# A change to a kernel

A Trainium2 kernel in raw Bass. Each change is traced through the code before it is run; then its result is given, and at the end why.

## The inputs

From the reference program:

~~~python
D_MODEL = 1024
BATCH = 1
SEQ = 512
DEPTH = 1
D_MIX = D_MODEL
GLA_HEADS = 4
GLA_DV = D_MIX // 2 // GLA_HEADS
GLA_DK = GLA_DV // 2
GLA_LOWRANK = 16
GLA_TAU = 16.0
GLA_CHUNK = 64
SWA_HEADS = 8
SWA_KV_HEADS = 2
SWA_HD = (D_MIX - GLA_HEADS * GLA_DV) // SWA_HEADS
SWA_WINDOW = 128
D_FF = 2816
CONV_K = 3
EPS = 1e-6
GLA_Q = GLA_HEADS * GLA_DK
GLA_K = GLA_HEADS * GLA_DK
GLA_V = GLA_HEADS * GLA_DV
GLA_R = GLA_HEADS * GLA_DV
SWA_Q = SWA_HEADS * SWA_HD
SWA_K = SWA_KV_HEADS * SWA_HD
SWA_V = SWA_KV_HEADS * SWA_HD
SPLITS = (GLA_Q, GLA_K, GLA_V, GLA_R, GLA_LOWRANK, SWA_Q, SWA_K, SWA_V)
P_IN = sum(SPLITS)
DEPTH_2 = 2
N_MIXERS = 3
HEAD_DIM = 64
BLOCK = 128
D_FF_2 = 4 * D_MODEL
A_HEADS = D_MODEL // HEAD_DIM
A_GROUPS = ((128, 1, 6), (512, 4, 5), (2048, 16, 5))
B_HEADS = D_MODEL // (2 * HEAD_DIM)
C_HEADS = D_MODEL // HEAD_DIM
C_KV_HEADS = 4
C_GROUP = C_HEADS // C_KV_HEADS
GRID_W = 64
ROPE_THETA = 10000.0
AXIS_ROPE_DIM = HEAD_DIM // 2
def setup_inputs(seed=0):
    out = dict(first_inputs(seed))
    for name, value in second_inputs(seed + 1).items():
        if name != "x":
            out[name + "_2"] = value
    return out
def setup_inputs(seed=0):
    import zlib
    import numpy as np
    out = dict(_drawn_inputs(seed))
    spreads = {}
    factors = {'mix_norm': 3.506,
     'b_alpha': 3.941,
     'gla_norm': 7.061,
     'q_norm': 8.0,
     'k_norm': 8.0,
     'sinks': 17.351,
     'ffn_norm': 4.826,
     'conv_b': 4.433,
     'norm_mix_g_2': 5.208,
     'norm_final_g_2': 8.303,
     'b_lambda_2': 4.96,
     'b_subln_g_2': 64.0,
     'norm_mlp_g_2': 8.0}
    for name, (base, spread) in spreads.items():
        noise = np.random.default_rng([zlib.crc32(name.encode()), seed]).standard_normal(out[name].shape)
        drawn = base * np.exp(spread * noise) if base else spread * noise
        out[name] = __import__('jax').numpy.asarray(drawn.astype(out[name].dtype))
    for name, factor in factors.items():
        out[name] = (out[name] * factor).astype(out[name].dtype)
    return out
~~~

## The kernel

This version passes the check below. Parts that the changes do not touch are left out, as marked.

~~~python
import math
from contextlib import ExitStack
import numpy as np
import concourse.bass as bass
from concourse import mybir
F32 = mybir.dt.float32
F32R = mybir.dt.float32r
ALU = mybir.AluOpType
ACT = mybir.ActivationFunctionType
P = 128
S = 512
D = 1024
KD = D // P
NQ = S // P
# ... lines 15 to 20 left out
PAIRS = 8
NEAR = 3
DIL = 4
CHUNK = 64
NCH = S // CHUNK
GH = 4
# ... lines 27 to 30 left out
N_IN = 18
# ... lines 32 to 34 left out
T_IN = 0
T_OUT = T_IN + N_IN
T_MLP1 = T_OUT + N_OUT
T_QKV = [0, 0]
T_WO = [0, 0]
T_MLP2 = [0, 0]
T_DOWN1 = T_MLP1 + N_UP1
_t = T_DOWN1 + N_DOWN1
for _l in range(2):
    T_QKV[_l] = _t
    T_WO[_l] = _t + 3 * PAIRS
    T_MLP2[_l] = T_WO[_l] + KD
    _t = T_MLP2[_l] + 2 * NF2
# ... lines 48 to 59 stand in the diff
IN_AT = {z: t for t, z in enumerate(IN_ORDER)}
SWN_TILES = [Z_SK, Z_SQ, Z_SQ + 1, Z_SQ + 2, Z_SQ + 3]
SWA_AT = 4
TURNS = [Z_SV, "kd0", "kd1", Z_GV, Z_GV + 1, Z_GV + 2, Z_GV + 3]
# ... lines 64 to 77 left out
for _name, _w in [("ident", P), ("flip", P), ("mean_d", P), ("mean_128", P), ("mean_64", P), ("gla_mask", P), ("reset", S)]:
    _ccols[_name] = (_n, _n + _w)
# ... lines 80 to 86 stand in the diff
        def sem(name):
            return ctx.enter_context(nc.semaphore(name))
        lse15 = sb("lse15", [P, 2, NQ, 15])
        small = sb("small", [P, 128])
        grp = sb("grp", [P, 6, NQ, 3])
# ... lines 92 to 96 left out
        xn_hi = sb("xn_hi", [P, KD, S], F32R)
# ... lines 98 to 101 left out
        with nc.sbuf_tensor("ff_space", [P, 2 * KD, S], F32) as early_space:
            with nc.sbuf_tensor("z", [P, N_IN, S], F32) as z, nc.sbuf_tensor("qkv", [P, 2, 3, S], F32) as qkv, \
                    nc.sbuf_tensor("prob", [P, 2, 2, S], F32) as prob, \
                    nc.sbuf_tensor("v_tok", [P, 2, 2, NQ, P], F32) as v_tok:
# ... lines 106 to 109 left out
        tmp = sb("tmp", [P, 4, S])
# ... lines 111 to 118 left out
        ff_hi, ff_lo, zr = arena[:, 0:KD], arena[:, KD:2 * KD], arena[:, 2 * KD:2 * KD + N_IN]
# ... lines 120 to 123 left out
        oT = z[:, 0:KD, :]
        pT = z[:, KD:2 * KD, :].rearrange("p (h k) s -> p h k s", h=2)
        banks = [ctx.enter_context(nc.psum_tensor(f"bank{i}", [P, S], F32)) for i in range(8)]
        G = banks[0:2]
        SC = banks[2:4]
        TR = banks[4:6]
        OB = banks[6]
        MB = banks[7]
        UP = banks[0:4]
        def pcol(name, a=0, b=None):
            s, e = _cols[name]
            return par[:, s + a:(e if b is None else s + b)]
        def ccol(name):
            s, e = _ccols[name]
            return con[:, s:e]
# ... lines 139 to 147 left out
        tile_done = sem("tile_done")
        evac = [sem(f"evac{i}") for i in range(2)]
        x_in_done = [sem(f"x_in{i}") for i in range(len(X_PARTS))]
        const_ready, acc_zero = sem("const_ready"), sem("acc_zero")
        sq_ready, acc_done, ss_done = sem("sq_ready"), sem("acc_done"), sem("ss_done")
# ... lines 153 to 171 left out
        up_done, up_scaled, down_done = sem("up_done"), sem("up_scaled"), sem("down_done")
        out_half = sem("out_half")
# ... lines 174 to 184 stand in the diff
        qk_high, qk_low = sem("qk_high"), sem("qk_low")
        pt_low, v_high = sem("pt_low"), sem("v_high")
# ... lines 187 to 212 left out
        def near(p):
            return p < NEAR
# ... lines 215 to 233 left out
        swa_v = v_tok[:, 0, 0]
        swn_y, swn_a, swn_b = (small[:, a:a + 8] for a in (24, 32, 40))
        neg_sinks = small[:, 56:64]
        acc = tmp[:, 2]
# ... lines 238 to 254 stand in the diff
            def load(m, p_, first=False):
                if not first:
                    sp.wait_ge(lo_ready, 2 * m + p_ - 1)
                if isinstance(m, int):
                    src = weights[2 * m + p_]
                else:
                    src = weights[bass.ds(2 * m + p_, 1)].rearrange("o p c -> (o p) c")
                sp.dma_start(stage[:, p_].rearrange("p k c -> p (k c)"), src).then_inc(stage_full[p_], 16)
            def loads(t0, t1):
                with sp.Fori(t0 // 2, t1 // 2) as m:
                    for p_ in range(2):
                        load(m, p_)
# ... lines 267 to 294 left out
            sp.dma_start(bucket, buckets).then_inc(buckets_in, 16)
# ... lines 296 to 302 left out
            sp.wait_ge(tables_saved, 48)
            sp.wait_ge(swa.maxed, 8 * 4)
            for l, core in enumerate((dil, dif)):
                if l == 1:
# ... lines 307 to 322 stand in the diff
            sp.wait_ge(out_sent, 16 * KD)
        @block.gpsimd
        def _(pool):
            def split_lo(m, p_):
                pool.wait_ge(hi_ready, 2 * m + p_ + 1)
                pool.wait_ge(tile_done, 2 * m + p_ - 1)
# ... lines 329 to 343 left out
            def split_t(t):
                split_lo((T_QKV[1] + t) // 2, t % 2)
# ... lines 346 to 373 left out
        def _(pe):
            skip = [0]
# ... lines 376 to 420 left out
            def tiles(t0, t1, hi, lo, nk=KD, ready=None, n=None):
                if ready is not None:
                    tile(t0 // 2, 0, hi, lo, nk, ready)
                    if n is not None:
                        norm(n)
                    tile(t0 // 2, 1, hi, lo, nk)
                    t0 += 2
                with pe.Fori(t0 // 2, t1 // 2) as m:
                    for p_ in range(2):
                        tile(m, p_, hi, lo, nk)
# ... lines 431 to 761 left out
            def segment(T, t, a, b):
                for j in range(a // 24, (b + 23) // 24):
                    dense(T, t + j, max(a - 24 * j, 0), min(b - 24 * j, 24))
            def layer_a():
                c, T = dil, T_QKV[0]
                E = T // 2 - skip[0]
                def run(p, a, b):
                    segment(T, 3 * p + 2, a, b)
# ... lines 770 to 782 left out
                def score_far(p):
                    projected(p, 1)
                    pe.wait_ge(c.maxed, 8 * p)
                    for n in range(NQ):
                        cols = slice(n * P, (n + 1) * P)
# ... lines 788 to 791 left out
                def turn_p(p, n):
# ... lines 793 to 800 left out
                def turn_far(p):
                    pe.wait_ge(c.copied, far_steps(p))
                    for h in range(2):
                        pe.wait_ge(c.scaled, far_steps(p) + h + 1)
                        for n in range(NQ):
                            mm = pe.transpose(TR[h][:, n * P:(n + 1) * P], far_prob[:, p % 2, h, n], ccol("flip"))
                        mm.then_inc(c.turned, 1)
                def turn_v(p):
                    projected(p, 2)
                    if p:
                        pe.wait_ge(c.v_ready, p)
                    for n in range(NQ):
                        mm = pe.transpose(MB[:, n * P:(n + 1) * P], qkv[:, p % 2, 2, n * P:(n + 1) * P], ident)
                    mm.then_inc(c.vt_done, 1)
                def value(p):
                    pe.wait_ge(c.copied, 8 * (p + 1) if near(p) else far_steps(p + 1))
                    pe.wait_ge(c.v_ready, p + 1)
                    if p:
                        pe.wait_ge(c.o_read, p)
                    for n in range(NQ):
                        a, b = c.ranges(p, n) if near(p) else (n, n + 1)
                        cols = slice(n * P, (n + 1) * P)
# ... lines 823 to 834 stand in the diff
                run(0, 0, 18)
                score(0, 0)
# ... lines 837 to 846 left out
                for p in range(1, NEAR):
                    score(p, 0)
                    run(p, 0, 18)
                    turn_p(p - 1, 3)
# ... lines 851 to 938 stand in the diff
                def run(p, a, b):
                    segment(T, 3 * p + 2, a, b)
                def score(p, n):
                    u = p % 2
                    if 4 * p + n >= 2:
                        pe.wait_ge(c.maxed, 8 * p + 2 * n - 2)
# ... lines 945 to 953 left out
                def turn_p(p, n):
# ... lines 955 to 962 left out
                def turn_v(p):
                    t = 3 * p + 4 if p < PAIRS - 1 else B_V
                    pe.wait_ge(evac[t % 2], E + t // 2 + 1)
                    if p:
                        pe.wait_ge(post_t, p)
                    for n in range(NQ):
                        mm = pe.transpose(OB[:, n * P:(n + 1) * P], qkv[:, p % 2, 2, n * P:(n + 1) * P], ident)
                    mm.then_inc(c.vt_done, 1)
                def value(p):
                    pe.wait_ge(pt_low, 4 * p + 4)
                    pe.wait_ge(c.v_ready, p + 1)
                    for i, (va, pa) in enumerate(((0, 0), (1, 0), (0, 1))):
                        for k in range(NQ):
                            mm = pe.matmul(OB[:], v_split[:, p % 2, va, k], pT_split[:, pa, k], start=(i == 0 and k == 0),
                                           stop=(i == 2 and k == NQ - 1))
                    mm.then_inc(c.o_done, 1)
# ... lines 979 to 988 left out
                def out_first(d):
                    out_part(T + 3 * PAIRS, E + 12, d, 0)
# ... lines 991 to 1023 left out
                pe.wait_ge(post_lo, PAIRS + 4)
# ... lines 1025 to 1028 left out
                value(p - 1)
                dense(T, B_V, 22, 24)
                turn_p(p, 0)
                out_first(0)
# ... lines 1033 to 1040 stand in the diff
                turn_p(p, 3)
                out_first(4)
                value(p)
                out_first(5)
# ... lines 1045 to 1047 left out
                pe.wait_ge(post_lo, 2 * PAIRS - 1)
                out_part(T + 3 * PAIRS, E + 12, 0, 1, [4, 5, 6])
                out_part(T + 3 * PAIRS, E + 12, 1, 1, [4, 5, 6])
                pe.wait_ge(post_lo, 2 * PAIRS)
# ... lines 1052 to 1072 left out
        def _(act):
            skip = [0]
# ... lines 1075 to 1090 left out
            def splits_x(t0, name):
# ... lines 1092 to 1285 left out
            with act.Fori(0, NF1 // 2) as i:
                for j in range(2):
# ... lines 1288 to 1298 left out
                    act.activation(f1_hi[:, bass.ds(2 * i + j, 1)].rearrange("p o s -> p (o s)"), UP[2 * j][:],
                                   ACT.Copy).then_inc(ffh_ready, 1)
            load_exp_and_ln()
            n_split = 2
            for d in range(KD):
# ... lines 1304 to 1307 left out
                act.wait_ge(evac[d % 2], T_MLP1 // 2 + WO_HALVES + d // 2 + 1)
                act.activation(xn_hi[:, d], x[:, d], ACT.Copy, scale=pcol("mix2a", d, d + 1)).then_inc(xh_ready, 1)
                act.activation(tmp[:, d % 2], x[:, d], ACT.Square).then_inc(sq_ready, 1)
# ... lines 1311 to 1316 stand in the diff
                def exp_both(p, n):
                    a, b = c.ranges(p, n)
# ... lines 1319 to 1324 left out
                def exp_far(p):
                    for n in range(NQ):
                        if n % 2 == 0:
                            act.wait_ge(c.negated, 4 * NEAR + 2 * (p - NEAR) + n // 2 + 1)
                        for h in range(2):
                            s, pr = 2 * n + h, far_prob[:, p % 2, h, n]
                            act.activation(pr, pr, ACT.Exp, bias=lse_nm[:, p, s:s + 1],
                                           accum_out=lse_sm[:, p, s:s + 1]).then_inc(c.expd, 1)
                def copy_p(p, n):
                    a, b = c.ranges(p, n)
                    for h in range(2):
                        act.wait_ge(c.turned, 8 * p + 2 * n + h + 1)
                        if n == 0 and h == 0 and p:
                            act.wait_ge(c.o_done, p)
# ... lines 1339 to 1348 stand in the diff
                        copy_p(p - 1, 2)
                    split_t(3 * p + 3)
                    exp_both(p, 0)
                    split_t(3 * p + 4)
                    if p:
                        copy_p(p - 1, 3)
                    exp_both(p, 1)
                    copy_p(p, 0)
                    exp_both(p, 2)
# ... lines 1358 to 1404 stand in the diff
                root(4)
                def split_t(t):
                    split_hi((T + t) // 2, t % 2)
                def qk_split_high(p, j):
                    t = (3 * p - 1 + j) if p else j
                    act.wait_ge(evac[t % 2], E + t // 2 + 1)
                    act.activation(qk_split[:, p % 2, j, 0], qkv[:, p % 2, j], ACT.Copy).then_inc(qk_high, 1)
                def v_split_high(p):
                    act.wait_ge(c.vt_done, p + 1)
                    if p >= 2:
                        act.wait_ge(c.o_done, p - 1)
                    act.activation(v_split[:, p % 2, 0], OB[:].rearrange("p (t f) -> p t f", t=NQ), ACT.Copy).then_inc(v_high, 1)
# ... lines 1417 to 1423 left out
                def copy_p(p, n):
                    act.wait_ge(c.turned, 4 * p + n + 1)
                    if n == 0 and p:
                        act.wait_ge(c.o_done, p)
                    act.activation(pT_split[:, 0, :, n * P:(n + 1) * P], TR[0][:].rearrange("p (k s) -> p k s", k=NQ),
                                   ACT.Copy).then_inc(c.copied, 1)
# ... lines 1430 to 1445 left out
                for p in range(PAIRS):
# ... lines 1447 to 1456 left out
                    copy_p(p, 0)
                    if p < PAIRS - 1:
# ... lines 1459 to 1468 stand in the diff
                    if p:
                        head_high(p - 1)
# ... lines 1471 to 1511 left out
        def _(dve):
# ... lines 1513 to 1531 left out
            def add_tiles_x(t0, n, name):
# ... lines 1533 to 1611 left out
            def project(t):
                dve.wait_ge(tile_done, t + 1)
                dve.tensor_tensor(z[:, IN_ORDER[t]], G[t % 2][:], rstd[:], ALU.mult).then_inc(evac[t % 2], 1)
# ... lines 1615 to 1641 left out
            def token_major(i):
                dve.wait_ge(turned_in, i + 1)
                dst = (swa_v, kd_tok[0], kd_tok[1], *(gv_tok[:, h] for h in range(GH)))[i]
# ... lines 1645 to 1666 left out
            def gating(i):
                dve.wait_ge(gla_t, i + 1)
                dlink(dve.tensor_tensor(gla_x[i], gla_x[i], z[:, Z_GR + i], ALU.mult))
                dve.wait_ge(sig_done, i + 1)
                dve.tensor_tensor(gla_x[i], gla_x[i], gla_sig[i], ALU.mult).then_inc(gla_x_ready, 1)
            def gla_low(i):
                dve.wait_ge(gla_hi, i + 1)
                dve.tensor_tensor(ff_lo[:, HEAD_AT[i]], gla_x[i], ff_hi[:, HEAD_AT[i]].bitcast(F32), ALU.subtract).then_inc(gla_lo, 1)
            def pair_low(p):
                dve.wait_ge(swa_hi, p + 1)
                dve.tensor_tensor(ff_lo[:, PAIR_AT[p]], OB[:], ff_hi[:, PAIR_AT[p]].bitcast(F32), ALU.subtract).then_inc(swa_lo, 1)
            def add_half(T, d, half):
                s = 4 * half + d // 2 + 1
# ... lines 1680 to 1686 stand in the diff
                dve.wait_ge(acc_zero, n)
                for d in range(KD + 1):
                    if d < KD:
                        add_half(T, d, 1)
                    if d:
                        dve.wait_ge(sq_ready, n * KD + d)
                        dve.wait_ge(acc_done, n * KD + d - 1)
                        dve.tensor_tensor(acc, acc, tmp[:, (d - 1) % 2], ALU.add).then_inc(acc_done, 1)
                    if d < KD:
                        dve.wait_ge(xh_ready, n * KD + d + 1)
                        dve.scalar_tensor_tensor(out=xn_lo[:, d], in0=x[:, d], scalar=pcol(name, d, d + 1),
                                                 in1=xn_hi[:, d].bitcast(F32), op0=ALU.mult, op1=ALU.subtract).then_inc(xn_ready, 1)
# ... lines 1699 to 1842 left out
            def layer_a():
                c, T = dil, T_QKV[0]
                dve.wait_ge(rstd_ready, 3)
                def project(p, j):
# ... lines 1847 to 1851 left out
                    if j == 0:
                        dst = dst[:, :, ::-1]
                    dve.scalar_tensor_tensor(out=dst, in0=src, scalar=(0.125 if j == 0 else 1.0), in1=rs, op0=ALU.mult,
                                             op1=ALU.mult).then_inc(evac[t % 2], 1)
                def v_copy(p):
                    dve.wait_ge(c.vt_done, p + 1)
                    dve.tensor_copy(v_tok[:, p % 2, 0], MB[:].rearrange("p (t f) -> p t f", t=NQ)).then_inc(c.v_ready, 1)
                def o_copy(p):
                    dve.wait_ge(c.o_done, p + 1)
                    if near(p):
                        dve.tensor_copy(oT[:, p], OB[:]).then_inc(c.o_read, 1)
                    else:
                        dve.tensor_copy(oT[:, p].rearrange("p (s n) -> p n s", n=NQ),
                                        OB[:].rearrange("p (n s) -> p n s", n=NQ)).then_inc(c.o_read, 1)
# ... lines 1866 to 1881 left out
                def maximum_far(p):
# ... lines 1883 to 1903 left out
                def scale_far(p):
# ... lines 1905 to 1907 left out
                    dve.wait_ge(c.recd, 4 * NEAR + p - NEAR + 1)
# ... lines 1909 to 1912 left out
                def low(p):
                    dve.wait_ge(gate_hi, p + 1)
                    dve.tensor_tensor(ff_lo[:, p], tmp[:, p % 2], ff_hi[:, p].bitcast(F32), ALU.subtract).then_inc(post_lo, 1)
                def gating(p):
                    i = sum(p >= first for first in GATES) - 1
# ... lines 1918 to 1924 stand in the diff
                for p in range(NEAR):
                    if p:
# ... lines 1927 to 1936 left out
                    if p:
                        o_copy(p - 1)
# ... lines 1939 to 1963 stand in the diff
                dlink(dve.tensor_tensor(own.rearrange("p n (q h) -> p n q h", h=2), own.rearrange("p n (q h) -> p n q h", h=2),
                                        lse_nm[:, 0:NEAR].rearrange("p q (n h) -> p n q h", h=2), ALU.subtract))
# ... lines 1966 to 1990 stand in the diff
                dlink(dve.tensor_tensor(far_lse, far_lse, lse_nm[:, NEAR:PAIRS].rearrange("p q (n h) -> p n q h", h=2),
                                        ALU.subtract))
                dve.tensor_reduce(m3, each, mybir.AxisListType.X, ALU.max).then_inc(grp_d, 1)
# ... lines 1994 to 2000 stand in the diff
                dve.wait_ge(grp_d, 8)
                dve.tensor_reduce(s3, grp[:, 2], mybir.AxisListType.X, ALU.add).then_inc(grp_d, 1)
                dve.wait_ge(grp_d, 9)
                dve.reciprocal(s3, s3).then_inc(grp_d, 1)
                dve.wait_ge(grp_d, 10)
# ... lines 2006 to 2029 stand in the diff
                def project(p, j):
                    t = (4 + 3 * p if p < PAIRS - 1 else B_V) if j == 2 else (3 * p - 1 + j if p else j)
                    dve.wait_ge(tile_done, T + t + 1)
                    dst = qkv[:, p % 2, j].rearrange("p (n s) -> p n s", n=NQ)
                    src, rs = G[t % 2][:].rearrange("p (n s) -> p n s", n=NQ), rstd[:].rearrange("p (n s) -> p n s", n=NQ)
                    if j == 0:
                        dst = dst[:, :, ::-1]
                    dve.scalar_tensor_tensor(out=dst, in0=src, scalar=(0.125 if j == 0 else 1.0), in1=rs, op0=ALU.mult,
                                             op1=ALU.mult).then_inc(evac[t % 2], 1)
# ... lines 2039 to 2065 left out
                def turned_low(p, n):
                    dve.wait_ge(c.copied, 4 * p + n + 1)
                    cols = slice(n * P, (n + 1) * P)
                    dve.tensor_tensor(pT_split[:, 1, :, cols], TR[0][:].rearrange("p (k s) -> p k s", k=NQ),
                                      pT_split[:, 0, :, cols].bitcast(F32), ALU.subtract).then_inc(pt_low, 1)
# ... lines 2071 to 2086 left out
                    dve.tensor_tensor(qk_split[:, 0, j, 1], qkv[:, 0, j], qk_split[:, 0, j, 0].bitcast(F32),
                                      ALU.subtract).then_inc(qk_low, 1)
                last = PAIRS - 1
# ... lines 2090 to 2097 stand in the diff
                    combine(p, 0)
                    combine(p, 1)
                    if p < last:
                        project(p + 1, 0)
                    else:
                        project(p, 2)
                    turned_low(p, 0)
# ... lines 2105 to 2116 stand in the diff
                    if p == last:
                        add_out(2, 0)
                    turned_low(p, 2)
# ... lines 2120 to 2179 left out
    return np.concatenate([one_hot(every), masks(every), one_hot(own), masks(own)], axis=1).astype(np.float32)
# ... lines 2181 to 2201 left out
def _tiles(w):
    k, n = w.shape
    return w.reshape(k // P, P, n // P, P).transpose(2, 1, 0, 3).reshape(n // P, P, (k // P) * P)
def _halves(w):
    return _tiles(w).reshape(KD // 2, 2, P, 2, D // 2).transpose(3, 0, 2, 1, 4).reshape(KD, P, D)
def _weights(i):
# ... lines 2208 to 2211 left out
    seq = [_tiles(np.concatenate([sk, sv, heads, gq, gk, gv, gr], axis=1))[IN_ORDER]]
    wo = i["w_out"][0]
    low = wo[512:].reshape(8, 64, D)[[0, 4, 1, 5, 2, 6, 3, 7]].reshape(512, D)
    seq.append(_halves(np.concatenate([low[:384], wo[:512], low[384:]])))
    up = i["w_up"][0].reshape(D, 2, NF1, P).transpose(0, 2, 1, 3).reshape(D, 2 * FF1)
    seq.append(_tiles(up))
    down = _tiles(i["w_down"][0]).reshape(KD, P, NF1, P).transpose(0, 2, 1, 3)
    seq.append(down.reshape(N_DOWN1, KD, P, P).transpose(0, 2, 1, 3).reshape(N_DOWN1, P, D))
# ... lines 2220 to 2226 stand in the diff
        up, down = _tiles(i["mlp_w_in_2"][l]), i["mlp_w_out_2"][l]
        for n in range(NF2 // KD):
            seq += [up[KD * n:KD * n + KD], _tiles(down[D * n:D * n + D])]
    return np.concatenate(seq)
def _params(i):
# ... lines 2232 to 2235 left out
    def cols(v):
# ... lines 2237 to 2257 left out
def kernel(**inputs):
    import concourse.bacc as bacc
    from concourse.bass_utils import run_bass_kernel_spmd
    i = {k: np.asarray(v) for k, v in inputs.items()}
    arrays = {
# ... lines 2263 to 2269 stand in the diff
    }
    nc = bacc.Bacc("TRN2", target_bir_lowering=False, num_devices=1)
    args = [nc.dram_tensor(n, a.shape, F32, kind="ExternalInput").ap() for n, a in arrays.items()]
    tables = [nc.dram_tensor(f"table{l}", (16, w), F32, kind="Internal").ap() for l, w in enumerate((1024, 1024, 256))]
# ... lines 2274 to 2277 left out
~~~

## The check

Each version is built for the chip and then run in the instruction-level simulator with its race detector on. The run must end, and the outputs must be finite and agree with the reference within bounds. A version can fail by a data race, a semaphore race, a deadlock, NaN or inf, wrong values, a read of memory that it has not written, or a refusal by the build. The simulator fills memory that was never written with NaN and refuses most reads of bytes that still belong to an earlier tile.

## Change 1, to the kernel above

~~~diff
--- before.py
+++ after.py
@@ -48,12 +48,12 @@
 N_TILES = _t
 WO_HALVES = KD // 2
 EVAC_SKIP = (N_UP1 + N_DOWN1) // 2 - KD // 2 - WO_HALVES
-MLP2_SKIP = (EVAC_SKIP, EVAC_SKIP - WO_HALVES)
+MLP2_SKIP = (EVAC_SKIP - WO_HALVES, EVAC_SKIP - 2 * WO_HALVES)
 B_V = 3 * PAIRS - 1
-A_ORDER = ([(0, 0), (0, 1)] + [t for p in range(NEAR + 2) for t in ((p + 1, 0), (p + 1, 1), (p, 2))] +
-           [(6, 0), (6, 1), (7, 0), (7, 1), (5, 2), (6, 2), (7, 2)])
+FAR_AT = 3 * NEAR + 2
+A_ORDER = ([(0, 0), (0, 1)] + [t for p in range(NEAR) for t in ((p + 1, 0), (p + 1, 1), (p, 2))] +
+           [(p, j) for p in range(NEAR + 1, PAIRS) for j in range(2)] + [(p, 2) for p in range(NEAR, PAIRS)])
 A_AT = {t: i for i, t in enumerate(A_ORDER)}
-A_END = 3 * (NEAR + 2) + 2
 Z_SK, Z_SV, Z_SQ, Z_GQ, Z_GK, Z_GV, Z_GR = 0, 1, 2, 6, 8, 10, 14
 IN_ORDER = [Z_SK, Z_SV, Z_SQ, Z_GK, Z_GK + 1, Z_SQ + 1, Z_GV, Z_GV + 1, Z_GQ, Z_SQ + 2, Z_GQ + 1, Z_GV + 2, Z_GV + 3,
             Z_SQ + 3, Z_GR, Z_GR + 1, Z_GR + 2, Z_GR + 3]
@@ -80,7 +80,7 @@
     _n += _w
 N_CON = _n
 LAMBDA_INIT = 0.8 - 0.6 * math.exp(-0.3 * 1)
-def program(nc, x_in, params, consts, sel, buckets, swa_table, weights, tables, out):
+def program(nc, x_in, params, consts, buckets, swa_table, weights, tables, out):
     with ExitStack() as ctx:
         def sb(name, shape, dt=F32):
             return ctx.enter_context(nc.sbuf_tensor(name, shape, dt))
@@ -174,11 +174,11 @@
         tab_mm, tab_sb, tables_saved = sem("tab_mm"), sem("tab_sb"), sem("tables_saved")
         lam_sum, lam_exp = sem("lam_sum"), sem("lam_exp")
         grp_d, grp_a, grp_t, grp_row = sem("grp_d"), sem("grp_a"), sem("grp_t"), sem("grp_row")
+        gate_wide, gate_wide_act = sem("gate_wide"), sem("gate_wide_act")
         gate_mm, gated, gate_hi, post_ln = sem("gate_mm"), sem("gated"), sem("gate_hi"), sem("post_ln")
         post_sq, post_mm, post_t, post_hi, post_lo = (sem("post_sq"), sem("post_mm"), sem("post_t"),
                                                       sem("post_hi"), sem("post_lo"))
         scaled_out, final_ready, final_pool = sem("scaled_out"), sem("final_ready"), sem("final_pool")
-        sel_in = sem("sel_in")
         squared = sem("squared")
         xh_ready, xn_ready = sem("xh_ready"), sem("xn_ready")
         u_ready = sem("u_ready")
@@ -238,17 +238,26 @@
         eps_col = small[:, 96:97]
         decay = small[:, 0:16].rearrange("p (j c) -> p j c", j=2)
         lam_s, neg_lam = small[:, 16:20], small[:, 20:21]
-        selector = z[0:3, 16:18].rearrange("p a s -> p (a s)")
         near_row = tmp[0:1, 3]
         dif_bank = [SC, (TR[1], MB)]
-        GROUPS = [(0, 6), (6, 11), (11, 16)]
         GATES = [0, 3, 5, 6]
         gate_bank = [SC[0], SC[1], TR[0], TR[1]]
+        gate_tok = [z[:, 16], z[:, 17], prob[:, 0, 0], prob[:, 0, 1]]
+        gate_from = [(0, 0), (1, 1), (1, 2), (2, 2)]
         def toeplitz(table, p):
             w = table.shape[1]
             return bass.AP(tensor=table.tensor, offset=2 * p * w, ap=[[1, P], [w, 2], [1, EXT if w > EXT else P]])
         def far_steps(p):
             return 8 * NEAR + 2 * (p - NEAR)
+        def far_slot(p):
+            return (p - NEAR) % 4
+        def gate_parts(i):
+            a, b = gate_from[i]
+            dst = gate_tok[i].rearrange("p (n f) -> p n f", n=NQ)
+            if a == b:
+                return dst, grp[:, 5, :, a:a + 1].broadcast_to([P, NQ, P])
+            return (dst.rearrange("p n (h f) -> p n h f", h=2),
+                    grp[:, 5, :, a:b + 1].rearrange("p n (h o) -> p n h o", o=1).broadcast_to([P, NQ, 2, P // 2]))
         far_prob = prob[:].rearrange("p u h (n s) -> p u h n s", n=NQ)
         @block.sync
         def _(sp):
@@ -307,16 +316,17 @@
                     sp.wait_ge(dil.maxed, 8 * PAIRS)
                 for p in range(2):
                     bias_load(core, tables[l], p, p, None)
-                loads(T_QKV[l], T_QKV[l] + 6)
-                if l == 0:
-                    sp.wait_ge(tile_done, T_QKV[0] + 1)
-                    sp.dma_start(selector, sel).then_inc(sel_in, 16)
-                loads(T_QKV[l] + 6, T_QKV[l] + 8)
+                T = T_QKV[l]
+                loads(T, T + 8)
                 for p in range(1, PAIRS - 1):
                     bias_load(core, tables[l], p + 1, (p + 1) % 2, 8 * p)
-                    for t in range(T_QKV[l] + 3 * p + 5, T_QKV[l] + 3 * p + 8):
+                    a = 3 * p + 5 if l == 1 or p <= NEAR else 2 * p + 8
+                    for t in range(T + a, T + a + (3 if l == 1 or p < NEAR else 2)):
                         load(t // 2, t % 2)
-                loads(T_QKV[l] + 3 * PAIRS + 2, T_QKV[1] if l == 0 else N_TILES)
+                if l == 0:
+                    loads(T + 2 * PAIRS + 6, T_QKV[1])
+                else:
+                    loads(T + 3 * PAIRS + 2, N_TILES)
             for k in (0, 1, 2, 6, 3, 4, 5, 7):
                 sp.wait_ge(*((final_ready, k + 1) if k < OUT_DVE else (final_pool, k - OUT_DVE + 1)))
                 sp.dma_start(out[:, k], z[:, k]).then_inc(out_sent, 16)
@@ -823,12 +833,15 @@
                         for j in range(b - a):
                             for h in range(2):
                                 r = slice(64 * h, 64 * h + 64)
-                                mm = pe.matmul(OB[r, cols], v_tok[:, p % 2, 0, a + j, r], pT[:, h, j, cols], start=(j == 0),
+                                mm = pe.matmul(OB[r, cols], v_tok[:, p % 2, 0, a + j, r], pT[:, h, j if near(p) else far_slot(p), cols], start=(j == 0),
                                                stop=(j == b - a - 1))
                     mm.then_inc(c.o_done, 1)
                 def gate(i):
-                    pe.matmul(gate_bank[i][:], selector[:, GATES[i] * P:(GATES[i] + 1) * P], tmp[0:3, 3], start=True,
-                              stop=True).then_inc(gate_mm, 1)
+                    pe.wait_ge(*((gate_wide, i + 1) if i < 2 else (gate_wide_act, i - 1)))
+                    pe.wait_ge(*((c.maxed, 8 * PAIRS) if i < 2 else (c.copied, far_steps(PAIRS))))
+                    for n in range(NQ):
+                        mm = pe.transpose(gate_bank[i][:, n * P:(n + 1) * P], gate_tok[i][:, n * P:(n + 1) * P], ccol("flip"))
+                    mm.then_inc(gate_mm, 1)
                 tile(T // 2, 0, xn_hi, xn_lo, ready=(xn_ready, KD * 2, KD))
                 norm(2)
                 tile(T // 2, 1, xn_hi, xn_lo)
@@ -851,88 +864,89 @@
                     turn_v(p - 1)
                     score(p, 1)
                     run(p, 18, 36)
+                    turn_p(p, 0)
                     value(p - 1)
-                    turn_p(p, 0)
                     score(p, 2)
                     run(p, 36, 54)
                     turn_p(p, 1)
                     score(p, 3)
                     run(p, 54, 72)
                     turn_p(p, 2)
-                p = NEAR
-                run(p, 0, 18)
-                turn_p(p - 1, 3)
-                turn_v(p - 1)
-                score_far(p)
-                run(p, 18, 38)
-                value(p - 1)
-                run(p, 38, 60)
-                score_far(p + 1)
-                run(p, 60, 72)
-                p = NEAR + 1
-                turn_far(p - 1)
-                run(p, 0, 16)
-                turn_v(p - 1)
-                run(p, 16, 28)
-                value(p - 1)
-                run(p, 28, 44)
-                turn_far(p)
-                run(p, 44, 60)
-                score_far(p + 1)
-                run(p, 60, 72)
-                p = NEAR + 2
-                run(p, 0, 16)
-                turn_v(p - 1)
-                run(p, 16, 28)
-                value(p - 1)
-                run(p, 28, 44)
-                turn_far(p)
-                run(p, 44, 60)
-                score_far(p + 1)
-                run(p, 60, 66)
+                def far(a, b):
+                    segment(T, FAR_AT, a, b)
+                def out_first(d):
+                    out_part(T_WO[0], E + 12, d, 0)
+                far(0, 18)
+                turn_p(2, 3)
+                turn_v(2)
+                score_far(3)
+                far(18, 38)
+                value(2)
+                far(38, 60)
+                score_far(4)
+                far(60, 74)
+                turn_far(3)
+                far(74, 98)
                 pe.wait_ge(grp_d, 4)
-                pe.wait_ge(c.copied, far_steps(p + 1))
+                pe.wait_ge(c.copied, far_steps(4))
                 for n in range(NQ):
                     mm = pe.transpose(TR[0][0:1, n * P:(n + 1) * P], grp[:, 1, n, 0:1], ccol("flip"))
                 mm.then_inc(grp_t, 1)
-                run(p, 66, 78)
+                far(98, 106)
+                score_far(5)
+                far(106, 116)
                 pe.wait_ge(grp_row, 1)
+                turn_far(4)
+                far(116, 138)
+                pe.wait_ge(c.copied, far_steps(5))
                 for n in range(NQ):
                     mm = pe.matmul(TR[1][:, n:n + 1], near_row[:, n * P:(n + 1) * P], ident[0:1, 0:1], start=True, stop=True)
                 mm.then_inc(grp_t, 1)
-                run(p, 78, 106)
-                score_far(p + 2)
-                run(p, 106, 128)
-                turn_v(p)
-                run(p, 128, 138)
-                value(p)
+                far(138, 154)
+                score_far(6)
+                far(154, 162)
                 pe.wait_ge(grp_d, 5)
-                turn_far(p + 1)
-                run(p, 138, 152)
-                turn_v(p + 1)
-                run(p, 152, 161)
-                value(p + 1)
-                run(p, 161, 164)
-                pe.wait_ge(grp_d, 11)
-                pe.wait_ge(c.v_ready, PAIRS - 1)
-                for n in range(NQ):
-                    mm = pe.transpose(MB[0:3, n * P:(n + 1) * P], grp[:, 5, n, :], ccol("flip"))
-                mm.then_inc(grp_t, 1)
-                run(p, 164, 168)
-                turn_far(p + 2)
-                pe.wait_ge(grp_row, 2)
-                pe.wait_ge(sel_in, 16)
+                turn_far(5)
+                far(162, 202)
+                score_far(7)
+                far(202, 208)
+                turn_far(6)
+                far(208, 226)
+                turn_v(3)
+                far(226, 236)
+                value(3)
+                far(236, 248)
+                turn_v(4)
+                far(248, 254)
+                turn_far(7)
+                far(254, 262)
+                value(4)
+                far(262, 272)
+                turn_v(5)
                 gate(0)
-                turn_v(p + 2)
                 gate(1)
-                value(p + 2)
+                far(272, 284)
+                value(5)
+                far(284, 296)
+                turn_v(6)
                 gate(2)
                 gate(3)
-                for k in range(PAIRS):
+                far(296, 308)
+                value(6)
+                far(308, 312)
+                for k in range(4):
                     pe.wait_ge(post_lo, k + 1)
-                    for t in (T_WO[0], T_WO[0] + 1):
-                        part(t, ff_hi, ff_lo, [k], first=(k == 0), last=(k == PAIRS - 1))
-                tiles(T_WO[0] + 2, T_MLP2[0], ff_hi, ff_lo)
+                    for d in range(2):
+                        out_part(T_WO[0], E + 12, d, 0, [k])
+                turn_v(7)
+                out_first(2)
+                value(7)
+                for d in range(3, KD):
+                    out_first(d)
+                pe.wait_ge(post_lo, PAIRS)
+                for d in range(KD):
+                    out_part(T_WO[0], E + 12, d, 1)
+                skip[0] -= WO_HALVES
             def layer_b():
                 c, T = dif, T_QKV[1]
                 E = T // 2 - skip[0]
@@ -1033,8 +1047,9 @@
                 scores(p, 2)
                 turn_p(p, 1)
                 out_first(1)
+                out_part(T + 3 * PAIRS, E + 12, 2, 0, [0, 1])
                 head_norm(p - 1)
-                out_first(2)
+                out_part(T + 3 * PAIRS, E + 12, 2, 0, [2, 3])
                 turn_p(p, 2)
                 turn_v(p)
                 out_first(3)
@@ -1311,6 +1326,7 @@
             skip[0] = EVAC_SKIP
             def layer_a():
                 c, T = dil, T_QKV[0]
+                E = T // 2 - skip[0]
                 root(2)
                 def split_t(t):
                     split_hi((T + t) // 2, t % 2)
@@ -1339,10 +1355,10 @@
                         act.activation(pT[:, h, 0:b - a, n * P:(n + 1) * P],
                                        TR[h][:, 0:(b - a) * P].rearrange("p (k s) -> p k s", k=b - a), ACT.Copy).then_inc(c.copied, 1)
                 def copy_far(p):
-                    act.wait_ge(c.o_done, p)
+                    act.wait_ge(c.o_done, NEAR if p < PAIRS - 1 else NEAR + 1)
                     for h in range(2):
                         act.wait_ge(c.turned, far_steps(p) + h + 1)
-                        act.activation(pT[:, h, 0], TR[h][:], ACT.Copy).then_inc(c.copied, 1)
+                        act.activation(pT[:, h, far_slot(p)], TR[h][:], ACT.Copy).then_inc(c.copied, 1)
                 split_t(2)
                 for p in range(NEAR):
                     if p:
@@ -1358,47 +1374,70 @@
                     split_t(3 * p + 5)
                     copy_p(p, 1)
                     exp_both(p, 3)
-                p = NEAR
-                copy_p(p - 1, 2)
-                split_t(3 * p + 3)
-                split_t(3 * p + 4)
-                copy_p(p - 1, 3)
-                exp_far(p)
-                split_t(3 * p + 5)
-                for p in (NEAR + 1, NEAR + 2):
-                    split_t(3 * p + 3)
-                    if p == NEAR + 1:
-                        copy_far(p - 1)
-                    exp_far(p)
-                    split_t(3 * p + 4)
-                    copy_far(p)
-                    split_t(3 * p + 5)
+                def gate_high(p):
+                    act.wait_ge(gated, p + 1)
+                    act.activation(ff_hi[:, p], tmp[:, p % 2], ACT.Copy).then_inc(gate_hi, 1)
+                copy_p(2, 2)
+                split_t(12)
+                split_t(13)
+                copy_p(2, 3)
+                exp_far(3)
                 act.wait_ge(c.scaled, 8 * NEAR)
                 act.activation(lhe[:, 0].rearrange("p n (q h) -> p n q h", h=2),
                                lse_sm[:, 0:NEAR].rearrange("p q (n h) -> p n q h", h=2), ACT.Ln).then_inc(grp_a, 1)
+                split_t(14)
+                split_t(15)
+                copy_far(3)
                 act.wait_ge(grp_d, 2)
                 act.activation(lhe[:, 1], lhe[:, 1], ACT.Exp).then_inc(grp_a, 1)
+                exp_far(4)
                 act.wait_ge(grp_d, 3)
                 act.activation(grp[:, 1, :, 0:1], grp[:, 1, :, 0:1], ACT.Ln).then_inc(grp_a, 1)
-                split_t(3 * p + 6)
-                exp_far(p + 1)
-                split_t(3 * p + 7)
-                split_t(3 * p + 8)
-                exp_far(p + 2)
-                split_t(3 * p + 9)
-                copy_far(p + 1)
+                split_t(16)
+                split_t(17)
+                copy_far(4)
+                exp_far(5)
+                split_t(18)
+                split_t(19)
+                copy_far(5)
+                exp_far(6)
+                split_t(20)
+                split_t(21)
+                copy_far(6)
+                exp_far(7)
                 act.wait_ge(c.expd, 8 * PAIRS)
                 act.wait_ge(grp_d, 5)
                 act.activation(lse15[:, 0, :, 5:15].rearrange("p n (q h) -> p n q h", h=2),
                                lse_sm[:, NEAR:PAIRS].rearrange("p q (n h) -> p n q h", h=2), ACT.Ln).then_inc(grp_a, 1)
+                split_t(22)
                 act.wait_ge(grp_d, 7)
                 act.activation(lse15[:, 1], lse15[:, 1], ACT.Exp).then_inc(grp_a, 1)
-                split_t(3 * p + 10)
-                copy_far(p + 2)
-                for p in range(PAIRS):
-                    act.wait_ge(gated, p + 1)
-                    act.activation(ff_hi[:, p], tmp[:, p % 2], ACT.Copy).then_inc(gate_hi, 1)
-                splits_x(T_WO[0], "mlp2a")
+                split_t(23)
+                copy_far(7)
+                act.wait_ge(grp_d, 11)
+                for i in (2, 3):
+                    act.activation(*gate_parts(i), ACT.Copy).then_inc(gate_wide_act, 1)
+                gate_high(0)
+                gate_high(1)
+                split_t(24)
+                gate_high(2)
+                gate_high(3)
+                split_t(25)
+                gate_high(4)
+                gate_high(5)
+                split_t(26)
+                gate_high(6)
+                gate_high(7)
+                split_t(27)
+                split_t(28)
+                split_t(29)
+                for d in range(KD):
+                    if d % 2:
+                        split_t(30 + d // 2)
+                    act.wait_ge(evac[d % 2], E + 12 + WO_HALVES + d // 2 + 1)
+                    act.activation(xn_hi[:, d], x[:, d], ACT.Copy, scale=pcol("mlp2a", d, d + 1)).then_inc(xh_ready, 1)
+                    act.activation(tmp[:, d % 2], x[:, d], ACT.Square).then_inc(sq_ready, 1)
+                skip[0] -= WO_HALVES
             def layer_b():
                 c, T = dif, T_QKV[1]
                 E = T // 2 - skip[0]
@@ -1459,10 +1498,12 @@
                         qk_split_high(p + 1, 0)
                     exp_both(p, 2)
                     copy_p(p, 1)
+                    if p == 0:
+                        qk_split_high(1, 1)
                     exp_both(p, 3)
                     if p:
                         head_root(p - 1)
-                    if p < PAIRS - 1:
+                    if 0 < p < PAIRS - 1:
                         qk_split_high(p + 1, 1)
                     split_t(3 * p + 5)
                     copy_p(p, 2)
@@ -1680,7 +1721,7 @@
                 if d % 2:
                     dve.wait_ge(tile_done, T + s)
                 else:
-                    dve.wait_ge(out_half, s if T == T_OUT else s + KD)
+                    dve.wait_ge(out_half, s + KD * (T_OUT, T_WO[0], T_WO[1]).index(T))
                 dve.tensor_tensor(x[:, d], x[:, d], G[d % 2][:], ALU.add).then_inc(evac[d % 2], 1)
             def add_second(T, n, name):
                 dve.memset(acc, 0.0).then_inc(acc_zero, 1)
@@ -1918,7 +1959,12 @@
                     dve.wait_ge(gate_mm, i + 1)
                     if p >= 2:
                         dve.wait_ge(post_lo, p - 1)
-                    dve.tensor_tensor(tmp[:, p % 2], oT[:, p], gate_bank[i][:], ALU.mult).then_inc(gated, 1)
+                    dve.wait_ge(c.o_read, p + 1)
+                    dve.tensor_tensor(tmp[:, p % 2].rearrange("p (s n) -> p n s", n=NQ), oT[:, p].rearrange("p (s n) -> p n s", n=NQ),
+                                      gate_bank[i][:].rearrange("p (n s) -> p n s", n=NQ), ALU.mult).then_inc(gated, 1)
+                def spread_gate(i):
+                    dst, src = gate_parts(i)
+                    dve.tensor_copy(dst, src).then_inc(gate_wide, 1)
                 dve.memset(lse15[:, 0], NEG)
                 project(0, 0)
                 project(0, 1)
@@ -1939,25 +1985,14 @@
                     project(p + 1, 1)
                     scale(p, 2)
                     maximum(p, 3)
-                p = NEAR
-                scale(p - 1, 3)
-                project(p - 1, 2)
-                v_copy(p - 1)
-                maximum_far(p)
-                project(p + 1, 0)
-                o_copy(p - 1)
-                project(p + 1, 1)
-                scale_far(p)
-                maximum_far(p + 1)
-                for p in (NEAR + 1, NEAR + 2):
-                    project(p - 1, 2)
-                    v_copy(p - 1)
-                    project(p + 1, 0)
-                    o_copy(p - 1)
-                    scale_far(p)
-                    project(p + 1, 1)
-                    if p == NEAR + 1:
-                        maximum_far(p + 1)
+                scale(2, 3)
+                project(2, 2)
+                v_copy(2)
+                maximum_far(3)
+                project(4, 0)
+                o_copy(2)
+                project(4, 1)
+                scale_far(3)
                 own, e6 = lhe[:, 0], lhe[:, 1]
                 top, total = grp[:, 0, :, 0:1], grp[:, 1, :, 0:1]
                 dve.wait_ge(grp_a, 1)
@@ -1966,25 +2001,31 @@
                 dve.tensor_reduce(top.rearrange("p n o -> p (n o)"), own, mybir.AxisListType.X, ALU.max).then_inc(grp_d, 1)
                 dve.wait_ge(grp_d, 1)
                 dve.tensor_tensor(e6, own, top.broadcast_to([P, NQ, 6]), ALU.subtract).then_inc(grp_d, 1)
+                maximum_far(4)
+                project(5, 0)
                 dve.wait_ge(grp_a, 2)
                 dve.tensor_reduce(total.rearrange("p n o -> p (n o)"), e6, mybir.AxisListType.X, ALU.add).then_inc(grp_d, 1)
+                scale_far(4)
                 dve.wait_ge(grp_a, 3)
                 dve.scalar_tensor_tensor(out=total, in0=total, scalar=math.log(5 / 6), in1=top, op0=ALU.add,
                                          op1=ALU.add).then_inc(grp_d, 1)
-                maximum_far(p + 1)
-                project(p + 2, 0)
+                project(5, 1)
                 dve.wait_ge(grp_t, 1)
                 dve.tensor_copy(near_row.rearrange("p (n s) -> p n s", n=NQ)[:, :, ::-1],
                                 TR[0][0:1].rearrange("p (s n) -> p n s", n=NQ)).then_inc(grp_row, 1)
+                maximum_far(5)
+                project(6, 0)
+                scale_far(5)
                 dve.wait_ge(grp_t, 2)
                 dve.tensor_copy(lse15[:, 0, :, 4], TR[1][:, 0:NQ]).then_inc(grp_d, 1)
-                project(p + 2, 1)
-                scale_far(p + 1)
-                maximum_far(p + 2)
-                project(p, 2)
-                v_copy(p)
-                o_copy(p)
-                project(p + 1, 2)
+                project(6, 1)
+                maximum_far(6)
+                project(7, 0)
+                scale_far(6)
+                project(7, 1)
+                maximum_far(7)
+                project(3, 2)
+                v_copy(3)
                 each, e15, m3, s3 = lse15[:, 0], lse15[:, 1], small[:, 88:92], small[:, 92:96]
                 far_lse = each[:, :, 5:15].rearrange("p n (q h) -> p n q h", h=2)
                 dve.wait_ge(grp_a, 4)
@@ -1994,7 +2035,9 @@
                 dve.wait_ge(grp_d, 6)
                 dve.tensor_tensor(e15, each, m3.rearrange("p (n o) -> p n o", o=1).broadcast_to([P, NQ, 15]),
                                   ALU.subtract).then_inc(grp_d, 1)
-                v_copy(p + 1)
+                scale_far(7)
+                o_copy(3)
+                project(4, 2)
                 dve.wait_ge(grp_a, 5)
                 dve.tensor_reduce(grp[:, 2], e15.rearrange("p n (g h) -> p n g h", h=5), mybir.AxisListType.X,
                                   ALU.add).then_inc(grp_d, 1)
@@ -2006,24 +2049,43 @@
                 dve.scalar_tensor_tensor(out=grp[:, 5], in0=grp[:, 2], scalar=3.0,
                                          in1=s3.rearrange("p (n o) -> p n o", o=1).broadcast_to([P, NQ, 3]),
                                          op0=ALU.mult, op1=ALU.mult).then_inc(grp_d, 1)
-                dve.wait_ge(grp_t, 3)
-                dve.tensor_copy(tmp[0:3, 3].rearrange("p (s n) -> p n s", n=NQ),
-                                MB[0:3].rearrange("p (n s) -> p n s", n=NQ)).then_inc(grp_row, 1)
-                scale_far(p + 2)
-                project(p + 2, 2)
-                o_copy(p + 1)
+                v_copy(4)
+                dve.wait_ge(grp_d, 11)
+                spread_gate(0)
+                spread_gate(1)
+                o_copy(4)
+                project(5, 2)
+                v_copy(5)
                 gating(0)
-                v_copy(p + 2)
                 gating(1)
                 low(0)
+                o_copy(5)
+                low(1)
                 gating(2)
-                low(1)
-                o_copy(p + 2)
-                for p in range(3, PAIRS):
-                    gating(p)
-                    low(p - 1)
-                low(PAIRS - 1)
-                add_tiles_x(T_WO[0], 3, "mlp2a")
+                project(6, 2)
+                gating(3)
+                v_copy(6)
+                low(2)
+                low(3)
+                o_copy(6)
+                project(7, 2)
+                gating(4)
+                gating(5)
+                add_half(T_WO[0], 0, 0)
+                add_half(T_WO[0], 1, 0)
+                low(4)
+                v_copy(7)
+                low(5)
+                gating(6)
+                add_half(T_WO[0], 2, 0)
+                o_copy(7)
+                low(6)
+                gating(7)
+                add_half(T_WO[0], 3, 0)
+                low(7)
+                for d in range(4, KD):
+                    add_half(T_WO[0], d, 0)
+                add_second(T_WO[0], 3, "mlp2a")
             def layer_b():
                 c, T = dif, T_QKV[1]
                 dve.wait_ge(rstd_ready, 5)
@@ -2090,8 +2152,11 @@
                 for p in range(PAIRS):
                     if p:
                         project(p - 1, 2)
+                    if p > 1:
                         turned_low(p - 1, 3)
                     maximum(p, 0)
+                    if p == 1:
+                        turned_low(0, 3)
                     maximum(p, 1)
                     if p:
                         v_split_low(p - 1)
@@ -2105,12 +2170,14 @@
                     if p == last:
                         add_out(0, 0)
                     maximum(p, 2)
+                    if p == 0:
+                        project(1, 1)
                     maximum(p, 3)
                     turned_low(p, 1)
                     combine(p, 2)
-                    if p < last:
+                    if 0 < p < last:
                         project(p + 1, 1)
-                    else:
+                    elif p == last:
                         head_out(p - 1)
                         add_out(1, 0)
                     combine(p, 3)
@@ -2220,7 +2287,7 @@
     for l, (qkv, wo) in enumerate((("a_w_qkv_2", "a_w_o_2"), ("b_w_qkv_2", "b_w_o_2"))):
         w = i[qkv][0].reshape(D, 3, PAIRS, P).transpose(0, 2, 1, 3).reshape(D, 3 * D)
         if l == 0:
-            seq += [_tiles(w)[[3 * p + j for p, j in A_ORDER]], _tiles(i[wo][0])]
+            seq += [_tiles(w)[[3 * p + j for p, j in A_ORDER]], _halves(i[wo][0])]
         else:
             order = [0, 1] + [3 * q + j for p in range(PAIRS - 1) for q, j in ((p + 1, 0), (p + 1, 1), (p, 2))] + [B_V]
             seq += [_tiles(w)[order], _halves(i[wo][0])]
@@ -2263,7 +2330,6 @@
         "x_in": np.ascontiguousarray(i["x"][0].reshape(S, KD, P).transpose(2, 1, 0)),
         "params": _params(i),
         "consts": _constants(),
-        "sel": (np.repeat([0] * 6 + [1] * 5 + [2] * 5, 64)[None] == np.arange(3)[:, None]).astype(np.float32),
         "buckets": _buckets(),
         "swa_table": _swa_table(),
         "weights": _weights(i),
~~~

### Trace

1. Hunks in order.
 - Constants: MLP2_SKIP, FAR_AT, A_ORDER; A_END goes.
 - `program`: the `sel` argument goes.
 - Semaphores: gate_wide and gate_wide_act added, sel_in removed.
 - Views: gate_tok on z[:,16], z[:,17], prob[:,0,0], prob[:,0,1]; far_slot over pT; gate_parts.
 - SP: layer A load order.
 - PE: `value` slot, transposing gates into SC/TR, near reorder, far schedule, half-split output product.
 - PE layer B: tile d=2 split around head_norm.
 - ACT layer A: far copies, gate_high, final loop. ACT layer B: qk_split_high(1,1) earlier.
 - DVE: out_half base, gating, spread_gate, far schedule. DVE layer B: project(1,1) and turned_low(0,3) moved.
 - Host: `_halves` for layer A, `sel` dropped.

2. Tile order. A_ORDER gives indices 0..10 for the near part, 11..18 = (4,0),(4,1)...(7,0),(7,1), and 19..23 = (3,2)...(7,2). FAR_AT = 11; 13 tiles of 24 steps make 312, and the far calls run 0..312 without a gap.

3. Loads. `loads(T, T + 8)` gives 0..7; p=1: 8..10; p=2: 11..13; p=3: a=14, two tiles; p=4: 16,17; p=5: 18,19; p=6: 20,21; then `loads(T + 2 * PAIRS + 6` starts at 22. No tile is missed. Do bias waits block a needed load? Tiles 16,17 follow maxed 32, which is maximum_far(3); tile 16 is needed only at step 120. Tiles 20,21 follow maxed 48, maximum_far(5), before step 216. Closed.

4. ACT splits: 12..29, then `split_t(30 + d // 2)` for odd d gives 30..33, which includes the first two MLP tiles.

5. Near reorder: turn_p(p,0) now precedes value(p-1). Could scale(p,0) sit behind o_copy(p-1) on DVE, making a cycle? The lines after o_copy(p-1) are project(p+1,1), scale(p,2), maximum(p,3), so scale(p,0) comes earlier. copy_p(p,0) waits for `c.o_done, p`, which protects pT until value(p-1) finishes. value(p-1) needs copy_p(p-1,3), earlier on ACT.

6. Far slots: pairs 3..7 use 0,1,2,3,0. copy_far(3..6) waits for o_done 3, the end of near reads; copy_far(7) waits for 4, value(3) finished. PE issues value(3) at 236, before turn_far(7) at 254. No overwrite or cycle.

7. TR banks. The row transpose into TR[0] waits for copied far_steps(4)=26; turn_far(4) waits for grp_row 1. The column matmuls into TR[1] wait for far_steps(5)=28, and turn_far(5) waits for grp_d 5, DVE's read. Every change of owner has a wait.

8. Cycle test at step 98: PE waits for grp_d 4. DVE needs maximum_far(4) (scores at 60), project(5,0) (tile 13, done at 72), grp_a 2, scale_far(4), grp_a 3. ACT issues split 14, 15, copy_far(3) (turned at 74), Exp, exp_far(4), Ln. Nothing needs PE past 98. At 138, copied 28 needs copy_far(4) after split 17; tile 15 finished at 120. At 202, score_far(7) needs project(7,1) after scale_far(6); exp_far(6) follows copy_far(5), turned at 162. Closed.

9. Middle: turn_v(4) at 248 needs project(4,2), tile 20 done at 240, after scale_far(7) and o_copy(3). value(4) at 262 needs v_copy(4) behind grp_a 5; ACT's split 22 before it needs only tile 20. turn_v(5) at 272 needs project(5,2), tile 21 done at 264, after o_copy(4). turn_v(6) at 296 needs project(6,2) after o_copy(5) and low(1); value(5) is at 284. All move.

10. Buffer reuse: does project(5,0) overwrite q of pair 3 early? maximum_far(4) precedes it and the scores of 3 are older. project(5,2) follows v_copy(3). v_copy(5) replaces pair 3's tokens after o_copy(3); v_copy(6), v_copy(7) follow o_copy(4), o_copy(5). maximum_far(5) uses the parity of pair 3, whose turn precedes score_far(5) on PE; matmuls complete in program order per the Trainium skill's TensorE page ("MATMULs start and complete in program order" in substance).

11. Gates. spread_gate writes z[:,16:18] after grp_d 11, outside oT (0..7) and pT (8..15). ACT writes prob[:,0], last used by pair 6; copy_far(7) has waited for turns of pair 7, later than those of 6. `gate` waits for gate_wide or gate_wide_act. SC is free at maxed 64, TR at copied far_steps(8)=34. Each gate output is 512 fp32 columns, one bank, written by four transposes.

12. Gate values. Pair 5 holds heads 10 and 11, groups 1 and 2, matching (1,2); the others match too. grp is in dilated order, so column n*128+s is token 4s+n; gating views oT as (s n) and the bank as (n s), both giving token 4s+n. Each product takes one PSUM input. Values agree.

13. Tail. gating(p) waits for post_lo p-1 before reusing tmp[:,p%2]. ACT gate_high(2) follows split 24, which needs tile 22, complete at 288. PE's k loop needs post_lo 1..4; d=1 needs tile 23 evacuated, project(7,2), which DVE issues after low(3) and o_copy(6); value(6) precedes the loop. add_half(0,0) and (1,0) follow low(3), so the loop can end. out_first(2) needs split 25 (after gate_high(3)); value(7) needs v_copy(7) after low(4), whose gate_high(4) follows split 25. low(6) needs gate_high(6) after split 26, tile 24 done. No cycle.

14. Counts: layer A output now has 16 evacuations, 8 per bank, against 4: skip falls by 4 on PE and ACT, matching MLP2_SKIP. out_half: 8 per layer, bases 0, 8, 16. Odd d waits for tile_done T+s, and `_halves` packs d=2j, 2j+1 in tile 4*half+j. ACT's final threshold E+12+4+d//2+1 agrees. The body of out_part is left out; the verdict does not guess at it. No other use of A_END is printed.

15. Layer B, p=0: project(1,1) needs tile 3; its q/k slot 1 is unused before. ACT takes copy_p(0,1) first, and DVE has done turned_low(0,0). Could PE need turned_low(0,1) before tile 3 ends? The PE body is left out; the last pair's printed order puts turn_p 2 well after turn_p 1, so no cycle shows. turned_low(0,3) now follows maximum(1,0) but precedes maximum(1,1); project(0,2) still precedes it. For the last pair, d=2 needs G[0] freed by add_out(0,0), issued before maximum(7,2) and not behind head_out. Its accumulation is split as [0,1],[2,3], while head_norm has its own work between.

16. Host: arrays and parameters both lose `sel` in the same position. Net one more semaphore; no space is added.

17. No fault is established. The riskiest new access is ACT's write of prob[:,0] for gates 2 and 3, closed by copy_far(7)'s `act.wait_ge(c.turned, far_steps(p) + h + 1)`. Residual doubt lies in unprinted bodies of out_part and layer B. The forecast is a pass.

Verdict before the run: it passes the check (chance of passing: 82 in 100).

### Result

The version passed the check. It also gave the right result on a Trainium2 chip.

## Why change 1 passed

A near version failed with a data race:

~~~text
RaceCondition: Single-core race (core 0)
READ(z) without proper synchronization with prior op WRITE(z) which is DVE instruction #893, but this READ is only synchronized with DVE instructions through #890.
Prior Instruction I-10243 : DVE TensorCopy wait:S[dil_o]>=8 out=[dt.float32@z_set+3584:[[9216, 128], [1, 4], [4, 128]]] in=[dt.float32@bank6_set:[[512, 128], [1, 512]]]  update:S[dil_oread]++1
Current Instruction I-10246 : DVE TensorTensor wait:S[post_lo]>=6 out=[dt.float32@tmp_set+512:[[2048, 128], [1, 4], [4, 128]]] in=[dt.float32@z_set+3584:[[9216, 128], [1, 4], [4, 128]], dt.float32@bank5_set:[[512, 128], [1, 512]]] op=AluOpType.mult  update:S[gated]++1
~~~

From that version to this one:

~~~diff
--- before.py
+++ after.py
@@ -1960,4 +1960,5 @@
                     if p >= 2:
                         dve.wait_ge(post_lo, p - 1)
+                    dve.wait_ge(c.o_read, p + 1)
                     dve.tensor_tensor(tmp[:, p % 2].rearrange("p (s n) -> p n s", n=NQ), oT[:, p].rearrange("p (s n) -> p n s", n=NQ),
                                       gate_bank[i][:].rearrange("p (n s) -> p n s", n=NQ), ALU.mult).then_inc(gated, 1)
@@ -2079,6 +2080,6 @@
                 add_half(T_WO[0], 2, 0)
                 o_copy(7)
+                low(6)
                 gating(7)
-                low(6)
                 add_half(T_WO[0], 3, 0)
                 low(7)
~~~

The easiest place to break is `gating(p)` on DVE, which reads `oT[:, p]` soon after `o_copy(p)` wrote it on the same engine. The deciding rule is on the Trainium skill's VectorE page: the DRAIN does not make a same-engine read-after-write safe, and a semaphore does.

The wait `post_lo, p - 1` covers only some pairs. For p=6 it is satisfied by `low(4)`, issued after `o_copy(6)`. For p=7 it asks for 6, reached by `low(5)`, but `o_copy(7)` comes two instructions later than `low(5)`'s successor `gating(6)`: the order is `low(5)`, `gating(6)`, `add_half(T_WO[0], 2, 0)`, `o_copy(7)`. In the message these are DVE #890 to #893. The near version's `gating(7)` waited for `post_lo` 6, so it was ordered only through #890, while `o_copy(7)` was #893. The message names that write of z (`update:S[dil_oread]++1`) and that read.

`dve.wait_ge(c.o_read, p + 1)` asks for 8, which only `o_copy(7)` completes. Moving `low(6)` ahead of `gating(7)` does not change the `post_lo` value waited for. It puts work between copy and read, which likely hides latency. The wait alone supplies the order the detector wants. Each version on its own with only one of the two edits: not run.

The trace in hindsight. The forecast was right, but no step closed the access that decides the case. Step 13 came nearest: "gating(p) waits for post_lo p-1 before reusing tmp[:,p%2]" is true, yet it covers tmp only. The read of `oT[:, 7]` after `o_copy(7)` was not tested, and `c.o_read` at 8 is not mentioned. Step 17 named the write of prob[:,0] as riskiest instead. Steps 5, 14 and 15 leaned partly on left-out bodies (near-part DVE lines, `out_part`, layer B's PE code). The pass settles their doubts about deadlock and evacuation counts in the simulator, and the separate chip run gave the right result.

To carry over. A wait that guards buffer reuse may be met by an instruction issued before the writer, as `post_lo` 6 was for the last pair.
